# A change to a kernel

A Trainium2 kernel in raw Bass. Each change is traced through the code before it is run; then its result is given, and at the end why.

## The inputs

From the reference program:

~~~python
D_MODEL = 1024
BATCH = 1
SEQ = 256
DEPTH = 2
N_A_LAYERS = DEPTH // 2
N_B_LAYERS = DEPTH - N_A_LAYERS
D_FF = 4 * D_MODEL
NORM_EPS = 1e-6
CHUNK = 128
SGU_WIDTH = D_MODEL
SGU_GROUPS = 8
SGU_GROUP_DIM = SGU_WIDTH // SGU_GROUPS
N_HEADS = 16
N_KV_HEADS = 4
HEADS_PER_GROUP = N_HEADS // N_KV_HEADS
HEAD_DIM = D_MODEL // N_HEADS
CMP_BLOCK = 32
CMP_STRIDE = 16
CMP_HIDDEN = 4 * HEAD_DIM
SEL_BLOCK = 64
N_SELECT = 16
WINDOW = 512
Q_BLOCK = 16
N_BRANCH = 3
FORCE_SCORE = 1e4
DEPTH_2 = 1
GRID_W = 64
CTX_LEN = 256
D_MIX = D_MODEL
GLA_WIDTH = D_MIX // 2
GLA_HEADS = 4
GLA_DV = GLA_WIDTH // GLA_HEADS
GLA_DK = GLA_DV // 2
GLA_QK = GLA_HEADS * GLA_DK
GLA_LOWRANK = 16
GLA_TAU = 16.0
GLA_CHUNK = 64
SC_WIDTH = D_MIX - GLA_WIDTH
D_FF_2 = 2816
EPS = 1e-6
COL_K = 0
COL_V = COL_K + GLA_QK
COL_AF = COL_V + GLA_WIDTH
COL_AB = COL_AF + GLA_LOWRANK
COL_Q = COL_AB + GLA_LOWRANK
COL_OG = COL_Q + GLA_QK
COL_SB = COL_OG + GLA_WIDTH
COL_SC = COL_SB + SC_WIDTH
def setup_inputs(seed=0):
    out = dict(first_inputs(seed))
    for name, value in second_inputs(seed + 1).items():
        if name != "x":
            out[name + "_2"] = value
    return out
def setup_inputs(seed=0):
    import zlib
    import numpy as np
    out = dict(_drawn_inputs(seed))
    spreads = {}
    factors = {'a_ln_b': 3.484,
     'cmp_b1': 5.343,
     'cmp_b2': 3.077,
     'ctx_2': 3.372,
     'b_ada_2': 4.681,
     'g_post_mix_2': 3.356,
     'g_post_ffn_2': 3.361,
     'b_af_2': 5.338,
     'b_ab_2': 5.387,
     'g_head_2': 8.0,
     'b_sc_2': 32.502,
     'b_cf_2': 8.0}
    for name, (base, spread) in spreads.items():
        noise = np.random.default_rng([zlib.crc32(name.encode()), seed]).standard_normal(out[name].shape)
        drawn = base * np.exp(spread * noise) if base else spread * noise
        out[name] = jnp.asarray(drawn.astype(out[name].dtype))
    for name, factor in factors.items():
        out[name] = (out[name] * factor).astype(out[name].dtype)
    return out
~~~

## The kernel

This version passes the check below. Parts that the changes do not touch are left out, as marked.

~~~python
import concourse.bass as bass
from concourse import mybir
F32 = mybir.dt.float32
F32R = mybir.dt.float32r
BF16 = mybir.dt.bfloat16
I8 = mybir.dt.int8
ALU = mybir.AluOpType
ACT = mybir.ActivationFunctionType
AX = mybir.AxisListType
P = 128
T = 256
D = 1024
KT = D // P
# ... lines 14 to 30 left out
        self.bank = []
# ... lines 32 to 34 left out
    def m(self, src, mids=1, width=CH):
        self.nm.append(len(self.src))
        self.um.append(len(self.bank))
        self.mids(mids)
        self.kind.append("M")
        self.order.append(len(self.nm) - 1)
        self.width.append(width)
        self.parts.append(1)
        self.src.append(src)
        return len(self.nm) - 1
# ... lines 45 to 56 left out
    def last_use(self, bank, before=None):
        n = len(self.bank) if before is None else before
        return max([v + 1 for v in range(n) if self.bank[v] == bank], default=0)
def cols(w, c0, n=256):
    return w.rearrange("(k p) n -> p k n", p=P)[:, :, c0:c0 + n]
def rows(w, r0, n=2):
    return w.rearrange("(k p) n -> p k n", p=P)[:, r0:r0 + n, :]
def build(nc, I, out, upto="ffn2"):
# ... lines 65 to 67 left out
    pl = Plan()
    ada_w = {0: I["ada_w"][0], 1: I["ada_w"][1], 2: I["w_ada_2"][0], "kv": I["kv_ada_w"]}
    BATCH = [(0, 0), (0, 0), (0, 2048), (0, 3072), (1, 0), (0, 5120), ("kv", 0), (1, 2048), (2, 0), (1, 3072), (2, 0), (1, 5120),
# ... lines 71 to 90 left out
    def ada_load():
        a = len(pl.na)
        b = max(v for v in range(15) if FIRST[v] <= a)
        w, c0 = BATCH[b]
        i = a - FIRST[b]
        w = ada_w[w].rearrange("(k p) n -> p k n", p=P)
        if b in (S0X, S0):
            c0 = 512 * (b == S0)
            pl.a([w[:, 2 * i:2 * i + 2, 1024 * s + c0:1024 * s + c0 + 512] for s in range(2)], b)
        elif b in GATES:
            pl.a(w[:, 2 * i:2 * i + 2, c0:c0 + 1024], b)
        else:
            i = row_tile(b, i)
            pl.a(w[:, i:i + 1, c0:c0 + 2048], b)
# ... lines 105 to 108 left out
    if has("gmlp"):
        M_V, M_U, M_AO = [], [], []
        for j in range(12):
# ... lines 112 to 118 left out
            elif j < 8:
                M_U.append(pl.m(cols(I["a_w_in"][0], 256 * (j - 4))))
# ... lines 121 to 123 left out
    M_FF = {}
    FF_ADA = {0: [2, 2, 1, 2, 1, 2, 1, 2, 1, 2, 1, 2, 1, 2, 2, 0], 1: [2, 1, 1, 1, 1, 1, 1, 1, 1, 1, 1, 1, 1, 1, 1, 0]}
    FF_ENDS = {0: {4: S1, 7: G0B, 12: SKV, 14: G1A}, 1: {2: G1B, 6: G2A, 14: S2B}}
    def ends_at(f, c):
        return FF_ENDS[f].get(c)
# ... lines 129 to 141 stand in the diff
        pl.restart()
        kv_cols = lambda j: cols(I["kv_w"], 256 * j)
        M_KC = pl.m(kv_cols(0))
        ada_loads(4)
        M_VC, M_KS = [pl.m(kv_cols(j)) for j in (1, 2)]
        late = []
        q_cols = [(cols(I["b_w_in"][0], 256 * c), 1, CH) for c in range(4)]
        for n, (src, mids, width) in enumerate([(kv_cols(j), 1, CH) for j in (4, 3, 5)] + q_cols[0:1] +
                                               [(rows(I["cmp_w1"][j], 8 * c, 8), 0, CH) for j in range(2) for c in range(2)] +
                                               q_cols[1:2] + [(cols(I["b_w_in"][0], 1024, 48), 1, 384)] + q_cols[2:4]):
# ... lines 152 to 156 left out
        M_Q, M_CW, M_GT = [late[3], late[8], *late[10:12]], [late[4:6], late[6:8]], late[9]
# ... lines 158 to 161 left out
    if has("gla"):
        pl.restart()
        w2 = I["w_in_2"][0]
        M_K2 = pl.m(cols(w2, 0), 2)
        pl.bank[-1] = ADA_BANK
        M_AL = pl.m(cols(w2, 768, 128), 2, 1024)
# ... lines 168 to 171 left out
        M_Q2 = pl.m(cols(w2, 800))
        M_SC = [pl.m(cols(w2, 2080 + 256 * j)) for j in range(2)]
        M_SX = [pl.m(cols(w2, 2592 + 256 * j)) for j in range(2)]
        M_SB = [pl.m(cols(w2, 1568 + 256 * j)) for j in range(2)]
        M_OG = [pl.m(cols(w2, 1056 + 256 * j)) for j in range(2)]
# ... lines 177 to 180 left out
    if has("ffn2"):
# ... lines 182 to 185 left out
        M_UP[0], M_GA[0] = pl.m(cols(wup, 0), 0), pl.m(cols(wup, FF2), 0)
        for c in range(CF):
            if c + 1 < CF:
                M_UP[c + 1] = pl.m(cols(wup, 256 * (c + 1)), 0)
                M_GA[c + 1] = pl.m(cols(wup, FF2 + 256 * (c + 1)), 0)
# ... lines 191 to 200 left out
    def sb(name, shape, dt=F32, off=None):
        size = 1
        for s in shape[1:]:
            size *= s
        size *= {F32: 4, F32R: 4, BF16: 2, I8: 1}[dt]
        return nc.alloc_sbuf_tensor_at(name, shape, dt, offset=take(size) if off is None else off)
# ... lines 207 to 211 left out
    hcat = sb("hcat", [P, KT, 2, T], F32R)
    hh, hl = hcat[:, :, 0, :], hcat[:, :, 1, :]
    oK = take(16384)
    gcat = sb("gcat", [P, KT, 2, T], F32R, oK)
    gh, gl = gcat[:, :, 0, :], gcat[:, :, 1, :]
    oS = take(24576)
    yg = sb("yg", [P, 2, D], F32, oS)
    diag2 = sb("diag2", [P, 2, KT, P], F32R, oS)
    diag2_att = sb("diag2_att", [P, 2, KT, P], F32R, oK + 8192)
    t32 = sb("t32", [P, KT, T], F32, oS + 8192)
    h32 = sb("h32", [P, KT, T], F32, oS + 16384)
    gain = sb("gain", [P, D], F32, oS + 16384)
# ... lines 224 to 236 left out
    coef = sb("coef", [P, 14, KT])
    coef2 = sb("coef2", [P, 2, KT], F32R)
    csil = sb("csil", [P, 24])
    cpad = sb("cpad", [P, 2, KT, 32])
# ... lines 241 to 275 left out
    lr = r("lr", [P, 4, 2])
    rK = region(oK, oK + 16384)
    v_tm = rK("v_tm", [P, 2, D])
    u_fm = rK("u_fm", [P, KT, T])
    vrow = sb("vrow", [P, 6, P], F32, oS + 16384)
# ... lines 281 to 286 stand in the diff
    r = region(oP, LIMIT - 8192)
    kc = r("kc", [P, NG, NCP + T])
    kw = r("kw", [P, NG, T])
    HD1 = HD + 1
    v_s = r("v_s", [P, 2, NG, HD1])
# ... lines 292 to 311 left out
    qT = sb("qT", [P, KT, T], F32, oK)
    pp = [sb("pp_even", [P, 2, 768], F32, oK + 8192), sb("pp_odd", [P, 2, 768], F32, oS + 16384)]
    bsh = [sb(f"bsh{j}", [P, NG, T], F32, oS + 8192 + 4096 * j) for j in range(2)]
    pts = sb("pts", [P, 2, 1024], F32, oS + 8192)
    rS = region(oS, oS + 8192)
# ... lines 317 to 320 left out
    rS = region(oS + 16384, oS + 24576)
# ... lines 322 to 325 left out
    bw = [sb(f"bw{j}", [P, 2 * 16 * WIN + P - WIN], F32R, (oS, oK + 8192)[j]) for j in range(2)]
# ... lines 327 to 342 left out
    ctx_tm = sb("ctx_tm", [P, 2, D], F32, oS)
# ... lines 344 to 354 left out
    rS = region(oS, oS + 24576)
# ... lines 356 to 363 left out
    o2 = sb("o2", [P, 4, T], F32, oS + 16384)
    o4 = sb("o4", [P, 4, T], F32, oS + 20480)
# ... lines 366 to 372 left out
    banks = nc.alloc_psum_tensor("bank", [P, 8 * 512], F32)
    ps = [banks[:, 512 * i:512 * i + 512] for i in range(8)]
    def four(buf, slot):
        return buf[:, slot, 0:1024].rearrange("p (k a c) -> p k a c", a=4, c=32)
    def four_times(buf, slot):
        return four(buf, slot)[:, :, 0:1, :].broadcast_to([P, KT, 4, 32])
    sems = {}
    def sem(name):
        if name not in sems:
            sems[name] = nc.alloc_semaphore(name)
        return sems[name]
    raw_full = [sem(f"raw_full{i}") for i in range(RAW)]
    s_hi, s_lo, s_mm = sem("hi_ready"), sem("lo_ready"), sem("chunk_multiplied")
    s_ada, s_mac, s_sum = sem("ada_multiplied"), sem("ada_added"), sem("ada_partitions_summed")
    s_row, s_col, s_read, s_mod = sem("ada_rows_copied"), sem("ada_columns_ready"), sem("ada_columns_read"), sem("mod_ready")
    s_mid = sem("mid_evacuated")
# ... lines 389 to 396 left out
    BIAS = [C_ADAB + {0: 0, 1: 48, "kv": 96, 2: 112}[w] + c0 // P for w, c0 in BATCH]
# ... lines 398 to 408 left out
    s_yb, s_sqy, s_yg, s_x = sem("y_bank_complete"), sem("y_squares"), sem("y_times_gain"), sem("x_ready")
    s_sqx, s_xd, s_xT = sem("x_squares"), sem("norm_diagonal"), sem("x_normed_and_transposed")
    s_t, s_hh, s_h = sem("modulated"), sem("h_hi_ready"), sem("h_ready")
    s_diag, s_gmm, s_gain = sem("gain_diagonal"), sem("gain_rows_multiplied"), sem("gain_rows_ready")
    s_v, s_root = sem("half_of_the_squares"), sem("roots_ready")
# ... lines 414 to 419 stand in the diff
    s_bsh = [sem("k_cmp_shifted"), sem("v_cmp_shifted")]
    s_kcp, s_asm, s_aw = sem("keys_doubled"), sem("attention_masks_ready"), sem("cmp_weights_loaded")
    s_blk, s_hid, s_w2, s_kv = sem("cmp_blocks_split"), sem("cmp_hidden"), sem("cmp_second"), sem("keys_values_ready")
    s_gtT, s_gexp = sem("gates_turned"), sem("gates_exponentials")
    s_S, s_Sev, s_cx, s_nb, s_exp = (sem("scores"), sem("scores_evacuated"), sem("cmp_scores_shifted"), sem("max_ready"),
# ... lines 425 to 441 left out
    s_cm, s_cvh, s_cv, s_msr = sem("conv_multiplied"), sem("conv_high_ready"), sem("conv_split"), sem("gla_mean_squares_read")
    s_l4, s_r4 = sem("gla_mean_squares_logged"), sem("gla_rsqrt_guess")
    s_o4, s_o2, s_ms4, s_gs = sem("gla_heads_done"), sem("gla_squares"), sem("gla_mean_squares"), sem("gla_out_split")
    s_ue, s_tap, s_sil, s_fa, s_chi, s_cact = (sem("conv_input_ready"), sem("taps_added"), sem("conv_silu"),
                                               sem("conv_gated"), sem("conv_hi"), sem("conv_act_ready"))
# ... lines 447 to 453 stand in the diff
    def part(qt, br):
        return slice(PART[qt, br], PART[qt, br] + P * (qt + 1))
    def score_psum(hp, qt, br):
        c0 = [P * qt, (NCP + P) * qt + NCP][br == 0]
        return ps[2 * hp + br][:, c0:c0 + P * (qt + 1)]
    cmp_psum = banks[:, 0:2048].rearrange("p (h b) -> p h b", h=2)[:, :, 0:2 * (NCP + P)]\
        .rearrange("p h (t n) -> p h t n", t=2)[:, :, :, 0:NCP]
    def o_psum(qt, h, br):
        c0 = (3 * (h % 2) + br) * HD1
        return ps[6 + qt][:, c0:c0 + HD1]
# ... lines 464 to 480 left out
    def gain_diagonal(u):
        return diag2_att if u == U_ATT else diag2
# ... lines 483 to 485 left out
    with block:
# ... lines 487 to 529 left out
        def _(act):
# ... lines 531 to 562 left out
            def hi(m):
                full(act, pl.nm[m])
                if m >= SPL:
                    act.wait_ge(s_mm, m - SPL + 1)
                w = pl.width[m]
                if has("gla") and m == M_AL:
                    act.activation(four(whi, m % SPL), four_times(raw, pl.nm[m] % RAW), ACT.Copy).then_inc(s_hi, 1)
                    return
                act.activation(whi[:, m % SPL, 0:w], raw[:, pl.nm[m] % RAW, 0:w], ACT.Copy).then_inc(s_hi, 1)
# ... lines 572 to 575 left out
            def ada_row(b):
# ... lines 577 to 579 left out
                act.activation(stage[:, :], ps[ADA_BANK][:, :], ACT.Copy).then_inc(s_row, 1)
            def gain_row(u, half):
                act.wait_ge(s_gmm, 2 * u + half + 1)
                if u:
                    act.wait_ge(s_x, 4 * u)
                act.activation(gain[:, 512 * half:512 * half + 512], ps[GAIN_BANKS[u][half]][:, :], ACT.Copy).then_inc(s_gain, 1)
# ... lines 586 to 593 left out
            def y_squares(u, m, tt):
                for i in (2 * tt, 2 * tt + 1):
                    if i < 3:
                        act.wait_ge(s_yb, 3 * u + i + 1)
                    else:
                        act.wait_ge(s_mm, m + 1)
                    act.activation(junk[i], ps[i][:, :], ACT.Square, accum_out=ssy[:, tt, i % 2:i % 2 + 1]).then_inc(s_sqy, 1)
                act.wait_ge(s_sqy, 4 * u + 2 * tt + 2)
                root_of(ssy, tt)
            def x_squares(u, tt):
                for i in (2 * tt, 2 * tt + 1):
# ... lines 605 to 608 left out
                    act.activation(junk[i], x[:, tt, 512 * (i % 2):512 * (i % 2) + 512], ACT.Square,
# ... lines 610 to 620 left out
            def ctx_squares():
                act.wait_ge(s_ctx, 16)
                for i in range(4):
                    act.activation(junk[i], ctx_tm[:, i // 2, 512 * (i % 2):512 * (i % 2) + 512], ACT.Square,
                                   accum_out=ssc[:, i // 2, i % 2:i % 2 + 1]).then_inc(s_sqc, 1)
            def modulate(o, c, shift, transposed, banks=X_BANKS, kts=range(KT)):
# ... lines 627 to 646 left out
            if has("gmlp"):
                for j in range(2):
                    m = M_V[2 + j]
                    act.wait_ge(s_mm, m + 1)
                    for tt in range(2):
                        act.activation(v_tm[:, tt, 512 * j:512 * j + 512], ps[V_BANKS[j][tt]][:, :], ACT.Gelu_apprx_tanh).then_inc(s_mid, 1)
                    splits(m + 4)
                for j in range(4):
# ... lines 655 to 657 left out
                    act.wait_ge(s_mm, m + 1)
                    act.activation(u_fm[:, 2 * j:2 * j + 2, :], ps[pl.bank[pl.um[m]]][:, :].rearrange("p (k t) -> p k t", t=T),
                                   ACT.Gelu_apprx_tanh).then_inc(s_mid, 1)
                    splits(min(m + 4, M_AO[0] + 1))
                    if j == 0:
                        for b in range(2):
                            act.wait_ge(s_wsT, b + 1)
                            act.activation(wT[:, 4 * b:4 * b + 4, :], ps[b][:, :].rearrange("p (g t) -> p g t", g=4), ACT.Copy)\
# ... lines 666 to 670 left out
                gain_row(U_GMLP, 0)
                gain_row(U_GMLP, 1)
                splits(M_AO[3] + 2)
                end_of_stage(U_GMLP, M_AO[3], S0B)
            def ffn(f, u):
# ... lines 676 to 691 stand in the diff
                        gain_row(u, c - 14)
                    splits(m0 + min(2 * c + 4, 33))
                    if ends_at(f, c - 1) is not None:
                        ada_row(ends_at(f, c - 1))
                    if c == 8 and f == 0 and has("attn"):
# ... lines 697 to 722 left out
                end_of_stage(u, m0 + 31)
            if has("ffn0"):
                modulate(1, A_N2, S0B, (s_xT, 4))
                splits(M_FF[0] + 3)
                ffn(0, U_FF0)
            if has("attn"):
# ... lines 729 to 734 left out
                def evac(m, dst, view):
                    act.wait_ge(s_mm, m + 1)
                    act.activation(dst, view(mid_of(m)), ACT.Copy).then_inc(s_mid, 1)
                two = lambda b: b[:, :].rearrange("p (k t) -> p k t", k=2)
                act.wait_ge(s_h, 32)
                for j, (m, fm_) in enumerate(((M_KC, kc_fm), (M_VC, vc_fm))):
                    evac(m, fm_[:, :, :], two)
                    splits(m + 4)
                    act.wait_ge(s_mid, pl.um[m] + 1)
                    for half in range(2):
                        for par in range(2):
                            act.dma_start(bsh[j][64 * half:64 * half + 64, par:4:2, 0:T - half],
                                          fm_[64 * par:64 * par + 64, :, half:T]).then_inc(s_bsh[j], 16)
                for m, fm_, to in ((M_KS, ks_fm, kc[:, :, NCP:NCP + T]), (M_KW, kw_fm, kw[:, :, :])):
                    evac(m, fm_[:, :, :], two)
                    splits(m + 4)
                    act.wait_ge(s_mid, pl.um[m] + 1)
                    for half in range(2):
                        for par in range(2):
                            act.dma_start(to[64 * half:64 * half + 64, par:4:2, :], fm_[64 * par:64 * par + 64, :, :])\
# ... lines 755 to 762 left out
                for j in range(2):
                    act.wait_ge(s_mm, M_CW[j][1] + 1)
                    act.activation(ht[:, j, :], ps[j][0:WIN, 0:T], ACT.Copy).then_inc(s_ht, 1)
                    splits((M_GT, M_Q[2])[j] + 1)
                evac(M_Q[1], qT[:, 2:4, :], two)
                for j in range(2):
                    act.wait_ge(s_htT, j + 1)
                    for nt in range(2):
                        act.activation(hid[:, j, nt, :], ps[2 + j][:, WIN * nt:WIN * nt + WIN], ACT.Gelu_apprx_tanh,
                                       bias=vec[:, C_B1 + 2 * j + nt:C_B1 + 2 * j + nt + 1]).then_inc(s_hid, 1)
# ... lines 773 to 791 left out
                def copy_head(h):
# ... lines 793 to 796 left out
                    act.activation(pts[:, hp, 0:512], ps[4][:, :], ACT.Copy).then_inc(s_Tev, 1)
# ... lines 798 to 800 left out
                    act.activation(pts[:, hp, 512:512 + n], ps[5][:, 0:n], ACT.Copy).then_inc(s_Tev, 1)
                def high(p):
# ... lines 803 to 805 left out
                    act.activation(hh[:, p, :].rearrange("p (t n) -> p t n", t=2), turned(p), ACT.Copy).then_inc(s_oev, 1)
# ... lines 807 to 834 left out
            if has("gla"):
# ... lines 836 to 838 left out
                def evac2(m, which, dst, func=ACT.Copy, scale=1.0, view=two):
                    if which == 0:
                        act.wait_ge(s_mm, m + 1)
                    act.activation(dst, view(ps[pl.bank[pl.um[m] + which]]), func, scale=scale).then_inc(s_mid, 1)
# ... lines 843 to 848 left out
                for tt in range(2):
                    act.wait_ge(s_vc2, tt + 1)
                    act.activation(vctx[:, tt, :], ps[pl.bank[V2_CTX + tt]][:, :], ACT.Copy).then_inc(s_mid, 1)
# ... lines 852 to 863 left out
                for tt in range(2):
                    if tt:
                        act.wait_ge(s_mm, M_V2[1] + 1)
                    else:
                        act.wait_ge(s_vx2, 1)
                    act.activation(vx[:, tt, :], ps[pl.bank[V2_X + tt]][:, :], ACT.Copy).then_inc(s_mid, 1)
# ... lines 870 to 893 left out
                act.activation(st[:, :, :, :], ps[2][:, :].rearrange("p (a b c) -> p a b c", a=2, b=2), ACT.Copy).then_inc(s_ste, 1)
# ... lines 895 to 922 left out
                act.activation(cvh, sct[:, :, :], ACT.Copy).then_inc(s_cvh, 1)
# ... lines 924 to 940 left out
            if has("ffn2"):
# ... lines 942 to 944 left out
                def conv_epi(c):
                    act.wait_ge(s_mm, M_UP[c] + 1)
# ... lines 947 to 963 left out
                    act.activation(chi[:, c % 2, :], fa[:, :, :].rearrange("p k t -> p (k t)"), ACT.Copy).then_inc(s_chi, 1)
# ... lines 965 to 972 left out
        def _(dve):
# ... lines 974 to 994 left out
            def mac(a):
# ... lines 996 to 1006 left out
                c0 = 8 * condition(b)
# ... lines 1008 to 1033 left out
            def first_half(sums, tt):
                n_v[0] += 1
                dve.tensor_scalar(sv[:, 0, tt:tt + 1], sums[:, tt, 0:1], 0.25 / D, 0.25 * EPS, ALU.mult, ALU.add).then_inc(s_v, 1)
# ... lines 1037 to 1058 left out
            def update_x(u, e=None, between=None, late=None):
# ... lines 1060 to 1072 left out
                def add(i):
                    dve.wait_ge(s_yg, 4 * u + i + 1)
                    tt, n = i // 2, slice(512 * (i % 2), 512 * (i % 2) + 512)
                    dve.scalar_tensor_tensor(out=x[:, tt, n], in0=yg[:, tt, n], scalar=rsy[:, tt:tt + 1], in1=x[:, tt, n],
                                             op0=ALU.mult, op1=ALU.add).then_inc(s_x, 1)
# ... lines 1078 to 1119 left out
            def mods(b):
                dve.wait_ge(s_col, b + 1)
                if b in (S0X, S0):
                    q = slice(4 * (b == S0), 4 * (b == S0) + 4)
                    half = lambda a: a.rearrange("p (g n) -> p g n", n=8)[:, :, q]
                    dve.tensor_tensor(half(mod[:, S0, :]), ada_sums(b), half(vec[:, BIAS[b]:BIAS[b] + 16]), ALU.add).then_inc(s_read, 1)
                    dve.wait_ge(s_read, b + 1)
                    c, g = COEFS[S0]
                    dve.scalar_tensor_tensor(out=coef[:, c, q], in0=half(mod[:, S0, :])[:, 1, :], scalar=1.0,
                                             in1=vec[:, g + q.start:g + q.stop], op0=ALU.add, op1=ALU.mult).then_inc(s_mod, 1)
# ... lines 1130 to 1155 left out
            dve.tensor_tensor(sel2[:, :], marks[:, 0:2, 0], marks[:, 2:4, 0], ALU.add).then_inc(s_sel, 1)
# ... lines 1157 to 1167 left out
            split_h(0, hh, hl, range(4))
            splits(2)
            mods(S0)
            split_h(0, hh, hl, range(4, 8))
# ... lines 1172 to 1177 left out
            if has("gmlp"):
                splits(M_U[2] + 1)
                dve.wait_ge(s_mid, pl.um[M_V[3]] + 2)
# ... lines 1181 to 1185 left out
                link(dve.tensor_scalar(lr[:, 2, :], mv[:, :, 1], EPS, None, ALU.add))
# ... lines 1187 to 1192 left out
                link(dve.scalar_tensor_tensor(out=lr[:, 2, :], in0=lr[:, 3, :], scalar=1.5, in1=lr[:, 1, :], op0=ALU.add, op1=ALU.mult))
                for tt in range(2):
                    link(dve.tensor_scalar(v_tm[:, tt, :], v_tm[:, tt, :], mv[:, tt, 0:1], lr[:, 2, tt:tt + 1], ALU.subtract, ALU.mult))
                for tt in range(2):
                    link(dve.tensor_tensor(v_tm[:, tt, :], v_tm[:, tt, :], lng[:, :], ALU.mult))
                    dve.tensor_tensor(v_tm[:, tt, :], v_tm[:, tt, :], lnb[:, :], ALU.add).then_inc(s_vn, 1)
                mods(G0A)
                gain_diag(U_GMLP, G_N1)
                splits(M_AO[0] + 1)
                dve.wait_ge(s_h, 8)
                dve.wait_ge(s_mid, pl.um[M_U[3]] + 1)
                dve.wait_ge(s_mm, M_U[3] + 1)
                for b in range(4):
                    dve.wait_ge(s_mix, b + 1)
                    bias = bs_b[:, 2 * b:2 * b + 2, :].rearrange("p g (a t) -> p g a t", a=1).broadcast_to([P, 2, 2, P])
                    q = slice(2 * b, 2 * b + 2)
                    link(dve.tensor_tensor(t32[:, q, :].rearrange("p g (a t) -> p g a t", a=2),
                                           ps[4 + b % 3][:, :].rearrange("p (g a t) -> p g a t", g=2, a=2), bias, ALU.add))
                    link(dve.tensor_tensor(h32[:, q, :], t32[:, q, :], u_fm[:, q, :], ALU.mult))
                    link(dve.tensor_copy(hh[:, q, :], h32[:, q, :]))
                    dve.tensor_tensor(hl[:, q, :], h32[:, q, :], hh[:, q, :], ALU.subtract).then_inc(s_oa, 1)
# ... lines 1214 to 1216 left out
                splits(M_AO[3] + 2)
                if not has("ffn0"):
                    update_x(U_GMLP)
            def ffn(f, u, gain_of):
# ... lines 1221 to 1230 stand in the diff
                for c in range(16):
                    epi(c)
                    splits(m0 + min(2 * c + 4, 33))
                    if ends_at(f, c - 2) is not None:
# ... lines 1235 to 1237 left out
                    if c == 5 and f == 1 and has("gla"):
                        dve.wait_ge(s_sqc, 4)
                        link(dve.tensor_scalar(sv[:, 1, :], ssc[:, :, 0], 0.25 / D, 0.25 * EPS, ALU.mult, ALU.add))
                        link(dve.scalar_tensor_tensor(out=sv[:, 1, :], in0=ssc[:, :, 1], scalar=0.25 / D, in1=sv[:, 1, :],
                                                      op0=ALU.mult, op1=ALU.add))
                        n_v[0] += 1
                        dve.tensor_copy(sv[:, 0, :], sv[:, 1, :]).then_inc(s_v, 1)
                    if c == 7 and f == 1 and has("gla"):
                        dve.wait_ge(s_root, n_v[0])
                        link(dve.tensor_tensor(sv[:, 2, :], root[:, :], root[:, :], ALU.mult))
                        link(dve.tensor_tensor(sv[:, 2, :], sv[:, 2, :], sv[:, 1, :], ALU.add))
# ... lines 1249 to 1264 left out
            if has("ffn0"):
                update_x(U_GMLP, 1, late=S0B)
                split_h(1, hh, hl)
                splits(M_FF[0] + 3)
                ffn(0, U_FF0, G_N3)
            if has("attn"):
                update_x(U_FF0, 2, G1A)
                split_h(2, gh, gl)
                splits(M_KC + 3)
                split_h(3, hh, hl)
                splits(M_VW + 1)
                mods(S2X)
                def compress(j):
                    dve.wait_ge(s_bsh[j], 64)
                    if j:
                        dve.wait_ge(s_mm, M_VW + 1)
                    high, low = (bw[j][:, 16 * WIN * i:16 * WIN * i + 16 * WIN].rearrange("p (i w) -> p i w", w=WIN) for i in range(2))
                    for half in range(2):
                        src = bsh[j][:, :, 16 * half:16 * half + 240].rearrange("p g (c i two) -> p i g c two", c=NC, two=2)[:, :, :, :, 0]
                        pos = vec[:, C_POS + 16 * j + 8 * half:C_POS + 16 * j + 8 * half + 8]
                        pos = pos.rearrange("p (i a b) -> p i a b", a=1, b=1).broadcast_to([P, 8, NG, NC])
                        link(dve.tensor_tensor(blk[:, 8 * half:8 * half + 8, :, :], src, pos, ALU.add))
# ... lines 1287 to 1298 left out
                dve.tensor_scalar(kc[:, :, 0:NC], ps[0][:, 0:60].rearrange("p (g c) -> p g c", g=NG), b2k[:, 0:1], None, ALU.add)\
                   .then_inc(s_kv, 1)
                bias = b2v[0:64, :].rearrange("p (a n) -> p a n", a=1).broadcast_to([64, NG, HD])
                dve.tensor_tensor(vcs[0:64, :, 0:HD], ps[1][0:64, 0:256].rearrange("p (g n) -> p g n", g=NG), bias, ALU.add)\
# ... lines 1303 to 1340 left out
                def branches(p):
# ... lines 1342 to 1347 left out
                    dve.tensor_tensor(flat(o_tm[:, p % 2, :, :, :]), flat(osum), om4[:, :, 2, :], ALU.add).then_inc(s_osum, 1)
                def low(p):
                    dve.wait_ge(s_oev, p + 1)
                    r_ = lambda a: a[:, p, :].rearrange("p (t n) -> p t n", t=2)
                    dve.tensor_tensor(r_(hl), turned(p), r_(hh), ALU.subtract).then_inc(s_oh, 1)
# ... lines 1353 to 1382 left out
            if has("gla"):
# ... lines 1384 to 1386 left out
                for n, a in enumerate((alx, alc)):
                    dve.wait_ge(s_mid, pl.um[M_AL] + n + 1)
# ... lines 1389 to 1428 left out
                def conv(step):
# ... lines 1430 to 1436 left out
                    else:
                        dve.wait_ge(s_mid, pl.um[M_SB[1]] + 1)
                        dve.tensor_tensor(sct[:, :, :], sct[:, :, :], sbt[:, :, :], ALU.mult).then_inc(s_cm, 1)
                splits(M_SX[0] + 1)
                dve.wait_ge(s_mid, pl.um[M_Q2] + 1)
# ... lines 1442 to 1485 left out
                dve.tensor_tensor(hl[:, 0:4, :], o4[:, :, :], hh[:, 0:4, :], ALU.subtract).then_inc(s_gs, 1)
                gain_diag(U_GLA, G_N10)
                splits(M_WO[3] + 2)
            if has("ffn2"):
# ... lines 1490 to 1495 left out
                def conv_epi(c):
# ... lines 1497 to 1514 left out
                    dve.wait_ge(s_mm, M_GA[c] + 1)
# ... lines 1516 to 1534 left out
        def _(pe):
# ... lines 1536 to 1571 left out
            def gain_row(u, half):
                pe.wait_ge(s_diag, 2 * u + half + 1)
# ... lines 1574 to 1582 left out
            def x_transposes(e, tt, kts=range(KT)):
                pe.wait_ge(s_xd, 2 * e + tt + 1)
                for kt in kts:
                    c0 = T * (kt % 2) + P * tt
# ... lines 1587 to 1598 left out
            def ctx_transposes(b):
# ... lines 1600 to 1604 left out
                for kt in (2 * b, 2 * b + 1):
                    for tt in range(2):
                        c0 = T * (kt % 2) + P * tt
                        mm = pe.transpose(ps[ADA_BANK][:, c0:c0 + P], ctx_tm[:, tt, kt * P:kt * P + P], ident[:, :])
                mm.then_inc(s_cT, 1)
            def w_of(m, kts=KT):
                w = pl.width[m] // kts
                v = slice(0, pl.width[m])
                return (whi[:, m % SPL, v].rearrange("p (k n) -> p k n", n=w),
                        wlo[:, m % SPL, v].rearrange("p (k n) -> p k n", n=w))
            def feature_major(m, bank, ah, al, between=None):
                wh, wl = w_of(m)
# ... lines 1617 to 1626 left out
            def token_major(m, bank, ah, al, between=None):
                wh, wl = w_of(m)
# ... lines 1629 to 1639 left out
            def first_product(m, bank, ah, al, o, tm=False):
                wh, wl = w_of(m)
                for kt in range(KT):
                    pe.wait_ge(s_hh, 8 * o + kt + 1)
                    for i in range(2):
                        dst, s = bank[:, T * i:T * i + T], slice(P * i, P * i + P)
                        a, b, c = (ah[:, kt, s], wh[:, kt, :], wl[:, kt, :]) if tm else (wh[:, kt, s], ah[:, kt, :], None)
                        pe.matmul(dst, a, b, start=kt == 0 and i == 0, stop=False, skip_group_check=True)
                        if tm:
                            pe.matmul(dst, a, c, start=False, stop=False, skip_group_check=True)
                        else:
                            pe.matmul(dst, wl[:, kt, s], b, start=False, stop=False, skip_group_check=True)
                    pe.wait_ge(s_h, 8 * o + kt + 1)
                    for i in range(2):
                        dst, s = bank[:, T * i:T * i + T], slice(P * i, P * i + P)
                        a, b = (al[:, kt, s], wh[:, kt, :]) if tm else (wh[:, kt, s], al[:, kt, :])
                        mm = pe.matmul(dst, a, b, start=False, stop=False, skip_group_check=True)
                return mm
            def split_ready(m):
                pe.wait_ge(s_lo, m + 1)
            def mid_free(u):
                if pl.last_use(pl.bank[u], u):
                    pe.wait_ge(s_mid, pl.last_use(pl.bank[u], u))
            def linear_mid(m, ah, al, tm=False, o=None, between=None):
                u = pl.um[m]
                split_ready(m)
                mid_free(u)
                bank = ps[pl.bank[u]]
                if o is not None:
                    mm = first_product(m, bank, ah, al, o, tm)
                elif tm:
                    mm = token_major(m, bank, ah, al)
                else:
                    mm = feature_major(m, bank, ah, al, between)
                mm.then_inc(s_mm, 1)
            def tile_onto_y(m, ah, al, t, first=False):
                wh, wl = w_of(m, 2)
                s, n = slice(P * t, P * t + P), [slice(0, 512), slice(512, 1024)]
                for k in range(2):
                    a, b = ah(k, s), al(k, s)
                    for i, (st_, w) in enumerate(((a, wh), (a, wl), (b, wh))):
                        for half in range(2):
                            mm = pe.matmul(ps[2 * t + half][:, :], st_, w[:, k, n[half]], start=first and k + i == 0, stop=False,
                                           skip_group_check=True)
                return mm
            def last_tile_onto_y(m, ah, al, t):
                wh, wl = w_of(m, 2)
                s = slice(P * t, P * t + P)
                for half in range(2):
                    n = slice(512 * half, 512 * half + 512)
                    for k in range(2):
                        for st_, w in ((ah(k, s), wh), (ah(k, s), wl), (al(k, s), wh)):
                            mm = pe.matmul(ps[2 * t + half][:, :], st_, w[:, k, n], start=False, stop=False, skip_group_check=True)
                    if t + half < 2:
                        mm.then_inc(s_yb, 1)
                return mm
            def rows_onto_y(m, ah, al, first=False):
                split_ready(m)
                for t in range(2):
                    mm = tile_onto_y(m, ah, al, t, first)
                mm.then_inc(s_mm, 1)
            def last_rows_onto_y(m, ah, al):
                split_ready(m)
                for t in range(2):
                    mm = last_tile_onto_y(m, ah, al, t)
                mm.then_inc(s_mm, 1)
            def end_of_y(m, r0, r1, between, then):
                split_ready(m)
                tile_onto_y(m, *r0, 0)
                between()
                split_ready(m + 1)
                last_tile_onto_y(m + 1, *r1, 0)
                then()
                tile_onto_y(m, *r0, 1).then_inc(s_mm, 1)
                last_tile_onto_y(m + 1, *r1, 1).then_inc(s_mm, 1)
            def h_rows(k0):
                return (lambda k, s: hh[:, k0 + k, s]), (lambda k, s: hl[:, k0 + k, s])
            def ffn(f, o, u, meanwhile=dummies, first=lambda: None):
# ... lines 1718 to 1724 stand in the diff
                    return at_(fhi), at_(flo)
                boundary(2 * f + 1, meanwhile, first)
                ff_in(0, o=o)
                if f == 1:
                    ada_cols(S2)
                for c in range(15):
                    if c == 14:
                        pe.wait_ge(s_gain, 2 * u + 1)
                    ff_in(c + 1)
                    if ends_at(f, c - 1) is not None:
                        ada_sum(ends_at(f, c - 1))
# ... lines 1736 to 1742 stand in the diff
                        ada_chunks(FF_ADA[f][c])
                        if ends_at(f, c - 1) is not None:
                            ada_cols(ends_at(f, c - 1))
                def squares_ready():
                    pe.wait_ge(s_fact, c0 + 16)
# ... lines 1748 to 1752 left out
                end_of_y(m0 + 30, r14, (at_(fhi), at_(flo)), squares_ready, lambda: ada_cols(ends_at(f, 14)))
# ... lines 1754 to 1778 left out
            def v_tile(j, tt, ready=None, between=None):
                m, r = M_V[j], j // 2
                wh, wl = w_of(m, 4)
                dst, t = ps[V_BANKS[j % 2][tt]][:, :], slice(tt * P, tt * P + P)
                for k in range(4):
# ... lines 1784 to 1788 left out
                    pe.matmul(dst, hh[:, kt, t], wh[:, k, :], start=kt == 0, stop=False, skip_group_check=True)
                    if ready:
                        pe.wait_ge(s_h, kt + 1)
                    pe.matmul(dst, hl[:, kt, t], wh[:, k, :], start=False, stop=False, skip_group_check=True)
                if ready:
                    split_ready(m)
                for k in range(4):
                    kt = 4 * r + k
                    mm = pe.matmul(dst, hh[:, kt, t], wl[:, k, :], start=False, stop=kt == KT - 1, skip_group_check=True)
                if tt:
                    mm.then_inc(s_mm, 1)
            if has("gmlp"):
                pe.wait_ge(s_vec, 2)
                for j in range(4):
# ... lines 1803 to 1806 left out
                    else:
                        split_ready(M_V[j])
# ... lines 1809 to 1833 left out
                def mix(b):
                    for g in (2 * b, 2 * b + 1):
                        for tt in range(2):
                            c0 = (g % 2) * T + tt * P
# ... lines 1838 to 1842 left out
                pe.wait_ge(s_mid, pl.um[M_U[3]] + 1)
# ... lines 1844 to 1859 left out
            if has("attn"):
# ... lines 1861 to 1871 left out
                for j in range(2):
                    pe.wait_ge(s_blk, j + 1)
                    for c in range(2):
                        m = M_CW[j][c]
                        split_ready(m)
                        wh, wl = w_of(m)
# ... lines 1878 to 1883 left out
                        mm.then_inc(s_mm, 1)
# ... lines 1885 to 1893 left out
                wh, wl = w_of(M_GT)
# ... lines 1895 to 1899 left out
                mm.then_inc(s_mm, 1)
# ... lines 1901 to 1911 left out
                pe.wait_ge(s_mid, pl.um[M_GT] + 1)
# ... lines 1913 to 1917 left out
                def scores(p):
                    if p:
                        pe.wait_ge(s_Sev, 2 * p)
                    if p % 2 == 0:
                        pe.wait_ge(s_mid, pl.um[M_Q[p // 2]] + 1)
# ... lines 1923 to 1937 left out
                def turn(h):
# ... lines 1939 to 1942 left out
                    else:
                        pe.wait_ge(s_gexp, 1)
                        pe.wait_ge(s_mid, pl.um[M_Q[2]] + 1)
# ... lines 1946 to 1950 left out
                    for br in range(2):
                        for qt in range(2):
                            at_ = part(qt, br).start
                            for kt in range(qt + 1):
                                c0 = kt * T + (qt - kt) * P
# ... lines 1956 to 1976 left out
                for p in range(NPAIR):
# ... lines 1978 to 1987 left out
                    if p == 0:
                        pe.wait_ge(s_mid, pl.um[M_Q[3]] + 1)
# ... lines 1990 to 1992 left out
                tile_onto_y(M_BO[0], *h_rows(0), 1, True).then_inc(s_mm, 1)
# ... lines 1994 to 2010 left out
            if has("gla"):
# ... lines 2012 to 2017 left out
                first_product(M_K2, ps[pl.bank[pl.um[M_K2] + 1]], hh, hl, 6).then_inc(s_mm, 1)
                def linear_two(m, tm):
# ... lines 2020 to 2028 left out
                    mm.then_inc(s_mm, 1)
                def values_of(u, ah, al_, token_tile):
                    for j in range(2):
                        split_ready(M_V2[j])
                        wh, wl = w_of(M_V2[j], 4)
# ... lines 2034 to 2048 left out
                def own_tile(mm, j, tt):
                    if tt:
                        mm.then_inc(s_mm, 1)
# ... lines 2052 to 2055 left out
                pe.wait_ge(s_mid, pl.um[M_AL] + 2)
# ... lines 2057 to 2103 left out
                for m, levels in ((M_SC[0], (0, 1)), (M_SC[1], (2, 3)), (M_SX[0], (4,)), (M_SX[1], (5,)), (M_SB[0], (6,)),
                                  (M_SB[1], (7, 8)), (M_OG[0], ())):
                    linear_mid(m, hh, hl)
                    if m == M_SC[0]:
                        pe.wait_ge(s_mid, pl.um[M_Q2] + 1)
# ... lines 2109 to 2113 left out
                pe.wait_ge(s_mid, pl.um[M_OG[0]] + 1)
# ... lines 2115 to 2127 left out
                pe.wait_ge(s_mid, pl.um[M_OG[1]] + 1)
# ... lines 2129 to 2139 left out
            if has("ffn2"):
# ... lines 2141 to 2145 left out
                def up(m, bank, o=None):
                    split_ready(m)
                    if o is None:
                        feature_major(m, ps[bank], hh, hl).then_inc(s_mm, 1)
                    else:
                        first_product(m, ps[bank], hh, hl, o).then_inc(s_mm, 1)
# ... lines 2152 to 2178 left out
        def _(pool):
# ... lines 2180 to 2199 left out
            if has("attn"):
                pool.wait_ge(s_mm, M_FF[0] + 32)
# ... lines 2202 to 2210 left out
            if has("gla"):
                pool.wait_ge(s_mm, M_FF[1] + 1)
# ... lines 2213 to 2229 left out
                pool.wait_ge(s_mm, M_FF[1] + 32)
# ... lines 2231 to 2251 left out
                pool.wait_ge(s_mid, pl.um[M_SX[1]] + 1)
# ... lines 2253 to 2279 left out
~~~

## The check

Each version is built for the chip and then run in the instruction-level simulator with its race detector on. The run must end, and the outputs must be finite and agree with the reference within bounds. A version can fail by a data race, a semaphore race, a deadlock, NaN or inf, wrong values, a read of memory that it has not written, or a refusal by the build. The simulator fills memory that was never written with NaN and refuses most reads of bytes that still belong to an earlier tile.

## Change 1, to the kernel above

~~~diff
--- before.py
+++ after.py
@@ -129,13 +129,13 @@
     def ffn_loads(f):
         pl.restart()
         win, wout = I["ff_w_in"][f], I["ff_w_out"][f]
-        M_FF[f] = pl.m(cols(win, 0))
-        pl.m(cols(win, 256))
+        M_FF[f] = pl.m(cols(win, 0), 2)
+        pl.m(cols(win, 256), 2)
         for c in range(16):
             pl.m(rows(wout, 2 * c), 0)
             ada_loads(FF_ADA[f][c])
             if c < 14:
-                pl.m(cols(win, 256 * (c + 2)))
+                pl.m(cols(win, 256 * (c + 2)), 2)
     if has("ffn0"):
         ffn_loads(0)
     if has("attn"):
@@ -281,6 +281,8 @@
     r = region(oP, LIMIT)
     fr = r("fr", [P, 512])
     fm = r("fm", [P, 512])
+    rl = sb("rl", [P, 512], F32, oS + 20480)
+    cb = sb("cb", [P, 2, T], F32, oS + 22528)
     fhi = r("fhi", [P, 3, 512], F32R)
     flo = r("flo", [P, 3, 512], F32R)
     NC, NCP, HD, NG, NH = 15, 16, 64, 4, 16
@@ -414,6 +416,7 @@
     s_lv, s_lr, s_vn = sem("v_variance_ready"), sem("v_rsqrt_guess"), sem("v_normed")
     s_wsT, s_wTc, s_wT = sem("ws_transposed"), sem("ws_copied"), sem("ws_masked")
     s_mix, s_oa = sem("mixed"), sem("gmlp_out_split")
+    s_fu, s_rl, s_cb = sem("ffn_first_features_multiplied"), sem("ffn_relu_ready"), sem("ffn_low_halves_copied")
     s_fsq, s_fh, s_fact = sem("ffn_squared"), sem("ffn_hi"), sem("ffn_act_ready")
     s_out = sem("out_stored")
     s_ht, s_htT = sem("cmp_hidden_rows"), sem("cmp_hidden_transposed")
@@ -447,7 +450,7 @@
     d_ch, a_ch, g_ch = sem("vector_chain"), sem("scalar_chain"), sem("gpsimd_chain")
     U_GMLP, U_FF0, U_ATT, U_FF1, U_GLA, U_FF2 = range(6)
     N_UPD = [0, 1, 2, 3, 4, 5, 6][stage_n]
-    GAIN_BANKS = {U_GMLP: (5, 6), U_FF0: (6, 4), U_ATT: (6, 6), U_FF1: (6, 4), U_GLA: (4, 5), U_FF2: (7, 5)}
+    GAIN_BANKS = {U_GMLP: (5, 6), U_FF0: (6, 5), U_ATT: (6, 6), U_FF1: (6, 5), U_GLA: (4, 5), U_FF2: (7, 5)}
     CTX_STEPS = (9, 10, 11, 12)
     NPAIR = NH // 2
     PART = {(0, 0): 0, (0, 1): P, (1, 0): 2 * P, (1, 1): 4 * P}
@@ -676,16 +679,19 @@
                 m0, c0 = M_FF[f], 16 * f
                 u0 = pl.um[m0]
                 def epi(c):
-                    m = m0 + (2 * c - 1 if c else 0)
-                    act.wait_ge(s_mm, m + 1)
-                    if c0 + c > 0:
-                        act.wait_ge(s_fh, c0 + c)
-                        act.wait_ge(s_fsq, c0 + c)
-                    act.activation(fr[:, :], ps[pl.bank[u0 + c]][:, :], ACT.Relu).then_inc(s_mid, 1)
-                    act.wait_ge(s_mid, u0 + c + 1)
+                    for k in range(2 if c else 0):
+                        if k:
+                            act.wait_ge(s_mm, m0 + 2 * c)
+                        else:
+                            act.wait_ge(s_fu, 15 * f + c)
+                        act.wait_ge(s_mid, u0 + 2 * c + k - 1)
+                        act.activation(cb[:, k, :], ps[pl.bank[u0 + 2 * c + k]][:, T:2 * T], ACT.Copy).then_inc(s_cb, 1)
+                    act.wait_ge(s_mid, u0 + 2 * c + 2)
+                    act.activation(rl[:, :], fr[:, :], ACT.Relu).then_inc(s_rl, 1)
+                    act.wait_ge(s_rl, c0 + c + 1)
                     if c0 + c > 0:
                         act.wait_ge(s_fact, c0 + c)
-                    act.activation(fm[:, :], fr[:, :], ACT.Square).then_inc(s_fsq, 1)
+                    act.activation(fm[:, :], rl[:, :], ACT.Square).then_inc(s_fsq, 1)
                 for c in range(16):
                     epi(c)
                     if c >= 14:
@@ -1221,10 +1227,22 @@
                 m0, c0 = M_FF[f], 16 * f
                 mid0 = pl.um[m0]
                 def epi(c):
-                    dve.wait_ge(s_mid, mid0 + c + 1)
+                    m = m0 + (2 * c - 1 if c else 0)
+                    if c0 + c > 0:
+                        dve.wait_ge(s_rl, c0 + c)
+                    for k in range(2):
+                        half = fr[:, T * k:T * k + T]
+                        if c == 0:
+                            dve.wait_ge(s_mm, m + 1)
+                            dve.tensor_copy(half, ps[pl.bank[mid0]][:, T * k:T * k + T]).then_inc(s_mid, 1)
+                        else:
+                            dve.wait_ge(s_cb, 30 * f + 2 * c - 1 + k)
+                            dve.tensor_tensor(half, ps[pl.bank[mid0 + 2 * c + k]][:, 0:T], cb[:, k, :], ALU.add).then_inc(s_mid, 1)
+                    dve.wait_ge(s_mid, mid0 + 2 * c + 2)
                     if c >= 3:
                         dve.wait_ge(s_mm, m0 + 2 * (c - 3) + 3)
-                    dve.tensor_tensor(fhi[:, c % 3, :], fr[:, :], fr[:, :], ALU.mult).then_inc(s_fh, 1)
+                    dve.scalar_tensor_tensor(out=fhi[:, c % 3, :], in0=fr[:, :], scalar=0.0, in1=fr[:, :],
+                                             op0=ALU.max, op1=ALU.mult).then_inc(s_fh, 1)
                     dve.wait_ge(s_fh, c0 + c + 1)
                     dve.wait_ge(s_fsq, c0 + c + 1)
                     dve.tensor_tensor(flo[:, c % 3, :], fm[:, :], fhi[:, c % 3, :], ALU.subtract).then_inc(s_fact, 1)
@@ -1718,7 +1736,20 @@
                 m0, c0 = M_FF[f], 16 * f
                 u0 = pl.um[m0]
                 def ff_in(c, o=None):
-                    linear_mid(m0 + (2 * c - 1 if c else 0), hh, hl, o=o)
+                    if c == 0:
+                        linear_mid(m0, hh, hl, o=o)
+                        return
+                    m = m0 + 2 * c - 1
+                    split_ready(m)
+                    wh, wl = w_of(m)
+                    for nt in range(2):
+                        mid_free(u0 + 2 * c + nt)
+                        bank, n = ps[pl.bank[u0 + 2 * c + nt]], slice(P * nt, P * nt + P)
+                        for kt in range(KT):
+                            pe.matmul(bank[:, :], wh[:, kt, n], hcat[:, kt, :, :].rearrange("p s t -> p (s t)"),
+                                      start=kt == 0, stop=False, skip_group_check=True)
+                            mm = pe.matmul(bank[:, 0:T], wl[:, kt, n], hh[:, kt, :], start=False, stop=kt == KT - 1, skip_group_check=True)
+                        mm.then_inc(s_mm if nt else s_fu, 1)
                 def squares(c):
                     pe.wait_ge(s_fact, c0 + c + 1)
                     at_ = lambda b: (lambda k, s: b[:, c % 3, T * k + s.start:T * k + s.stop])
@@ -1736,7 +1767,7 @@
                     if c + 1 in CTX_STEPS and f == 1 and has("gla"):
                         ctx_transposes(CTX_STEPS.index(c + 1))
                     if c >= 13:
-                        pe.wait_ge(s_mid, u0 + c)
+                        pe.wait_ge(s_mid, u0 + 2 * c + 2)
                         gain_row(u, c - 13)
                     if c < 14:
                         rows_onto_y(m0 + 2 * c + 2, *squares(c), first=c == 0)
~~~

### Trace

1. The diff, hunk by hunk.
 - `ffn_loads`: each w_in chunk now takes two mids (32 per ffn, 16 before).
 - SBUF: `rl` at oS+20480 (2048 B) and `cb` at oS+22528 (2048 B), both inside the 24576 B at oS.
 - Semaphores `s_fu`, `s_rl`, `s_cb` are new.
 - `GAIN_BANKS` for U_FF0 and U_FF1 go from (6, 4) to (6, 5).
 - ScalarE `epi`: copies PSUM columns T:2T to `cb`, then Relu fr to `rl`, then Square `rl` to `fm`.
 - VectorE `epi`: evacuates or adds into `fr`, then max/mult into `fhi`.
 - TensorE `ff_in`: for c>0, one bank per 128-feature half, with hcat moving 512 columns.
 - TensorE gain wait becomes `s_mid >= u0 + 2c + 2`.

2. Arithmetic of `ff_in`. hcat[:, kt, :, :] is [P, 2, T], contiguous 512 elements, hh then hl. The bank gets wh·hh in 0:T and wh·hl in T:2T; wl·hh is added to 0:T. The output is one 2 KiB bank. `start` is set only at kt 0, on the full 512 columns, so the later wl product to 0:T accumulates on set bits. The sum 0:T + T:2T equals the old three products. Feature half nt goes to fr[:, T*nt : T*nt+T], matching the old layout where feature_major puts i at T*i. Values agree.

3. c=0. `linear_mid(m0)` uses u = um[m0] and writes both halves in bank[u0]. VectorE copies the halves from `pl.bank[mid0]` with two `s_mid` increments, so both mids are counted. Mid u0+1 has no product. mid_free for a later user of bank[u0+1] waits for the last user's count, u0+2, which is reached.

4. s_mid numbering. At c, VectorE increments for u0+2c and u0+2c+1, reaching u0+2c+2. ScalarE waits for that. In ScalarE's copy, `s_mid >= u0+2c+k-1`: c=1,k=0 gives u0+1; k=1 gives u0+2. cb[:, k] is read by add (c-1,k), whose increment takes s_mid to u0+2(c-1)+k+1 = u0+2c+k-1. This exactly closes the reuse of `cb`. For f=1, c=1, the count is based on um of that stage, the same form.

5. s_cb count: each ffn gives 30 increments. At c,k the copy is number 30f + 2(c-1)+k+1 = 30f+2c-1+k, as waited. s_fu: 15 per ffn (c=1..15), waited 15f+c. s_rl: c0+c+1 on ScalarE, one per c; VectorE waits c0+c before overwriting `fr`. All exact.

6. ScalarE waits on TensorE: k=0 on s_fu 15f+c, k=1 on `s_mm >= m0+2c`. m = m0+2c-1, so m+1 = m0+2c. The first half's bank is complete when s_fu fires, as the increment is on the last matmul of the half. VectorE's read of the bank for (c,k) follows s_cb, which followed the matmul. ScalarE read and VectorE read of the same bank are ordered by s_cb. No collision inside a pair.

7. Could s_mm be met out of order? m0+2c is in TensorE order: the rows chunk for c-2 is m0+2(c-2)+2 = m0+2c-2, issued before ff_in(c). Fine.

8. `fr` hazards. VectorE writes fr (c) after s_rl c0+c (ScalarE read of c-1 done). Its own earlier read, the fhi product for c-1, was followed by its wait `s_fh >= c0+c`. `fr` read for fhi waits s_mid u0+2c+2, which closes the same-engine read after write. The wait `c0 + c > 0` skips only the first. Before, ScalarE waited on s_fh for fr; now VectorE itself is the writer. Closed.

9. `rl` hazards. Relu at c writes rl while Square of c-1 may be in flight on the same engine. Is s_fsq c waited? The ScalarE wait on s_fsq was removed. Relu(c) waits s_mid u0+2c+2, which comes from VectorE's adds at c; VectorE issued them after its epi(c-1), which waited s_fsq c0+c. So Square(c-1) had completed. Closed through VectorE. `fm`: Square waits s_fact c0+c, the sub that reads fm. Closed. For c=0 of f=1, VectorE's f=0 epi(15) likewise waited s_fsq 16.

10. Aliasing at oS+20480. Among the tensors that lie there: yg (oS, 8192), t32 (oS+8192..16384), h32 (oS+16384..24576), `gain` (oS+16384..20480), vrow (oS+16384, 3072), pp_odd (oS+16384, 6144: ends 22528), o4, ctx_tm (oS..8192), the region at oS+16384..24576 and the gla region. `gain` ends where rl begins. h32 is written and read by VectorE in gmlp, before the ffn. rl's first write at c=0 needs s_mid u0+2, which VectorE raises after that. Closed for f=0. cb's first write follows at c=1. For f=1 the same. pp_odd is read in attention, whose outputs precede y and the norm. Closed.

11. Reverse direction: after ffn, the tail is rewritten in attention and gla, depending on s_h and y completed, with Square(15) waited by s_fact. The pool engine in f=1 writes gla data after `s_mm >= M_FF[1]+1`; whether its destinations reach oS+20480 is in left-out lines (region oS..oS+24576 exists there). ctx_tm takes oS..oS+8192 only. Nothing printed places a load at the tail.

12. Banks of mids. y uses banks 0-3, ada uses ADA_BANK, mids are from the remaining three: banks 4,5,6 by the mix code, ADA_BANK likely 7. Mids cycle after `restart`. With 32 mids, mid index i → 4+i%3. Mid pair 2c, 2c+1: c=15 → 30,31 → banks 4,5; c=14 → 28,29 → banks 5,6. Gain rows: gain_row(u, 0) at c=13, after ff_in(14), waits s_mid u0+28, i.e. mids 0..27; bank 6 is then read?

13. Order in TensorE at c=13: ff_in(14) is issued first, then `wait s_mid u0+2c+2 = u0+28`, then gain_row to bank 6. Under the cycle guess bank 6 holds mid 29, whose eviction would be u0+30. Test the old numbers: old c=13 waited s_mid u0+13, mids 0..12; ff_in(14) is mid 14 → bank 6 with 4+i%3; gain bank 6 would then clobber in the passing code. So the cycle differs from this guess. Old mids 13,14 live, 15 coming (needs a third, or waits on s_gain). Wait u0+13 frees mid 12, whose bank is the gain bank 6: 12%3=0 → bank 6. Old c=14: wait u0+14 frees mid 13, bank 4, so 13%3=1 → 4, 14%3=2 → 5. And mid 15 → bank 6 after `s_gain >= 2u+1` at c=14. This is consistent: cycle (6,4,5).

14. New cycle: mid 28%3=1 → 4, 29%3=2 → 5, 30 → 6, 31 → 4, 27 → 6. At c=13, waiting u0+28 frees mids 0..27, so bank 6 is free: right. ff_in(15), at c=14, waits s_gain 2u+1 and then uses banks 6 and 4. Second gain row at c=14: wait u0+30 frees 28 and 29; bank 5 (mid 29) is free and mids 30,31 use 6,4. GAIN_BANKS (6,5) matches.

15. Does the c=14 wait deadlock? s_mid u0+30 needs VectorE epi(14), needing ScalarE epi(14), which needs ff_in(14), already issued. VectorE epi(14) waits s_mm for m0+25, issued at c=11's rows. No cycle. ff_in(15) waits s_gain from ScalarE gain_row at its c=14, after its epi(14), whose wait s_mid u0+30 comes from VectorE. Fine. mid_free for mid 31 (bank 4): last use before is 28, s_mid 29, fine. In ff_in(c), mid_free(u0+2c) asks for mid 2c-3 evicted: done in epi(c-2). For c=1, mid 2 needs no bank use of this ffn; mid 3 needs bank of mid 0, s_mid u0+1, after VectorE c=0. Fine.

16. After ffn 0: first use of bank 6/4/5 by attention goes through `restart` and last_use, or through s_xT banks. X_BANKS for transposes may include 4-6; they come after `s_x`/s_sq, after all epi. Mid 0 has two `s_mid` counts, and a bank reused at count u0+1 could matter: bank[u0]=6 is reused by mid 3, whose mid_free waits last_use = u0+1 only. But VectorE's second half copy of bank 6 (c=0, k=1) gives u0+2. So ff_in(1) nt=1 writes bank[u0+3] with start while the k=1 copy of the same bank may still be reading.

17. Is that race closed? Between: TensorE's ff_in(1) nt=1 waits `s_mid >= u0+1`, satisfied by the k=0 copy. The k=1 copy reads bank[u0][T:2T]. Other waits before nt=1: split_ready(m0+1) is `s_lo >= m0+2`; VectorE does splits(M_FF[0]+3) before ffn, so the split is already done. ff_in(1) nt=0 takes 16 matmuls, no wait on VectorE. So nothing orders the copy (c=0,k=1) before the nt=1 matmul, unless `pl.mids` or `last_use` gives otherwise. `m` appends um then `self.mids(mids)`; the lines of mids are left out; the K2/AL users give each of their two products its own bank with `pl.um[m] + 1`, so the two mids of one chunk have different banks. With a three-cycle, mid 3 shares bank with mid 0.

18. Could the s_mid wait be covered by timing? The race detector looks at ordering, and the Trainium skill's PSUM page states that TensorE write with VectorE read in one bank × quadrant is a collision unless guarded. The matmul at nt=1 has `start=True` on all 512 columns, overlapping the columns read. ff_in(1) is issued in loop trip c=0, with no s_fact wait before it (squares(0) comes later). Both ffns share this.

19. Weighing: counts, gain banks, `rl`, `cb` and `fr` close. The one gap is mid 0's bank: its second half is evacuated under count u0+2, whereas mid 3's `mid_free` asks for u0+1. It follows from the bank cycle inferred in step 13 and holds on every schedule. The forecast is a data race at ff_in(1), nt=1.

Verdict before the run: it fails with a data race (chance of passing: 15 in 100).

### Result

The version failed with a data race.

~~~text
PsumBankConflict: PSUM bank conflict (core 0): PE WRITE(bank) and the earlier DVE READ(bank) both use PSUM bank 6, partitions 0-31, and nothing orders them: the earlier instruction is DVE instruction #145 and engine PE is only synchronized with DVE instructions through #144.
Prior Instruction I-2676 : DVE TensorCopy wait:S[chunk_multiplied]>=13 out=[dt.float32@fr_97_set+256:[[512, 128], [1, 256]]] in=[dt.float32@bank_set+3328:[[4096, 128], [1, 256]]]  update:S[mid_evacuated]++1
Current Instruction I-5612 :  PE Matmult wait:S[mid_evacuated]>=9 out=[dt.float32@bank_set+3072:[[4096, 128], [1, 512]]] in=[dt.float32r@hcat_53_set:[[4096, 128], [1, 512]], dt.float32r@whi_50_set+2176:[[6144, 128], [1, 128]]] start_tensor_calc=True stop_tensor_calc=False tile_size=(128, 128) tile_position=(0, 0) 
~~~

## Trying a fix

Steps 16 and 17 found it. PE's `s_mid` wait of 9 is u0+1 with u0 = 8; DVE's `s_mm` wait of 13 is m0+1. `bank_set+3328` is bank 6's second half, whose copy brings u0+2, the count the nt=1 product must await.

~~~diff
--- before.py
+++ after.py
@@ -1745,4 +1745,6 @@
                     for nt in range(2):
                         mid_free(u0 + 2 * c + nt)
+                        if c == 1 and nt:
+                            pe.wait_ge(s_mid, u0 + 2)
                         bank, n = ps[pl.bank[u0 + 2 * c + nt]], slice(P * nt, P * nt + P)
                         for kt in range(KT):
~~~

The new wait puts both c=0 copies before the product of mid 3, in both ffns. It cannot deadlock: those copies need only the finished `ff_in(0)` and, for f=1, the earlier `s_rl` count. Every later mid has one evacuation in its own bank. No count or space total changes. The remaining risk is a fault hidden behind this one: left-out users of the tail at oS+20480, or of bank 5, which now holds a gain row. Chance of passing: 83 in 100.

The patched version passed the check.

The run confirms that the added wait removes the conflict, with no further fault shown in either ffn; the patched version was not run on a chip. The patch cures the fault and keeps the whole change. It gives up only the overlap of mid 3's product with the second copy, which was the race.

## Why change 1 failed

The deciding rule is the code's: `mid_free` waits for `last_use(bank, before)`, the index of the bank's last mid plus one. It therefore assumes that this count arrives once the bank is fully read. Before the change each w_in chunk had one mid, and one Relu read the whole bank and made its one `s_mid` increment.

A chip could meet this fault. The Trainium skill's PSUM page says a TensorE write meeting a VectorE read in one bank and quadrant raises `PSUM_COLLISION`, and that colliding reads mostly return wrong data. If VectorE is late, TensorE wakes between the copies; the actual overlap is not run.

The trace in hindsight. Steps 16 and 17 decided it. Step 15 is false where it says "mid 3 needs bank of mid 0, s_mid u0+1, after VectorE c=0. Fine": u0+1 follows only the first of two copies, and c = 0 ends at u0+2. Step 16 corrects it. Step 12 is false in "mid index i → 4+i%3", "30,31 → banks 4,5" and "28,29 → banks 5,6": the cycle 6, 4, 5 gives 6 and 4 for mids 30 and 31, and 4 and 5 for mids 28 and 29, as steps 13 and 14 find. The message confirms bank 6 for mids 0 and 3. The allocator's lines are left out, so the cycle was inferred. Step 11 rests on left-out pool destinations, and step 16 on `X_BANKS`, whose value is not printed; the patched version's pass showed no fault at either.

To carry over. When one evacuation of a PSUM bank is split into several counted instructions, check that the count the bank's next writer waits for cannot be reached before the last of them completes. Booking an extra index for the same bank does not do this if the allocator ties that index to another bank.
